# A change to a kernel

A Trainium2 kernel in raw Bass. Each change is traced through the code before it is run; then its result is given, and at the end why.

## The inputs

From the reference program:

~~~python
D_MODEL = 1024
BATCH = 1
SEQ = 256
DEPTH = 2
N_MIXERS = 2
HEAD_DIM = 64
MEM_LEN = 256
MEM_HEADS = 4
MIX_HEADS = D_MODEL // HEAD_DIM - MEM_HEADS
SWA_Q_HEADS = MIX_HEADS
SWA_KV_HEADS = MIX_HEADS // 4
WINDOW = 128
BLOCK = 128
DIFF_HEADS = MIX_HEADS // 2
DIFF_V_DIM = 2 * HEAD_DIM
N_EXPERTS = 64
TOP_K = 8
N_GROUPS = 8
TOPK_GROUPS = 4
EXPERT_HIDDEN = D_MODEL // 4
SHARED_HIDDEN = D_MODEL // 4
ROUTED_SCALE = 2.5
MOE_BLOCK = 256
DN_ALPHA = (2.0 * DEPTH) ** 0.25
DN_BETA = (8.0 * DEPTH) ** -0.25
LN_EPS = 1e-5
NEG = -1e30
kernel_name = 'hybrid_swa_sink_diffattn_memxattn_moe_deepnorm'
_drawn_inputs = setup_inputs
def setup_inputs(seed: int = 0) -> dict:
    key = jax.random.key(seed)
    ks = jax.random.split(key, 24)
    D = D_MODEL
    n_a = (DEPTH + 1) // 2
    n_b = DEPTH // 2
    sd = D ** -0.5
    nrm = lambda k, shape, scale: jax.random.normal(k, shape, jnp.float32) * scale
    qa, kva = SWA_Q_HEADS * HEAD_DIM, SWA_KV_HEADS * HEAD_DIM
    qb, vb = DIFF_HEADS * 2 * HEAD_DIM, DIFF_HEADS * DIFF_V_DIM
    mq = MEM_HEADS * HEAD_DIM
    w_in_a = jnp.concatenate([nrm(ks[0], (n_a, D, qa + kva), sd),
                              nrm(ks[1], (n_a, D, kva), sd * DN_BETA),
                              nrm(ks[2], (n_a, D, mq), sd)], axis=-1)
    w_in_b = jnp.concatenate([nrm(ks[3], (n_b, D, 2 * qb), sd),
                              nrm(ks[4], (n_b, D, vb), sd * DN_BETA),
                              nrm(ks[5], (n_b, D, mq), sd)], axis=-1)
    w_mem_kv = jnp.concatenate([nrm(ks[6], (DEPTH, D, mq), sd),
                                nrm(ks[7], (DEPTH, D, mq), sd * DN_BETA)], axis=-1)
    return {
        'x': nrm(ks[8], (BATCH, SEQ, D), 1.0),
        'mem': nrm(ks[9], (BATCH, MEM_LEN, D), 1.0),
        'w_in_a': w_in_a,
        'sinks': nrm(ks[10], (n_a, SWA_Q_HEADS), 0.5),
        'w_in_b': w_in_b,
        'lambda_qk': nrm(ks[11], (n_b, 4, HEAD_DIM), 0.1),
        'subln_g': 1.0 + nrm(ks[12], (n_b, DIFF_V_DIM), 0.02),
        'w_mem_kv': w_mem_kv,
        'w_out': nrm(ks[13], (DEPTH, D, D), sd * DN_BETA),
        'ln_g': 1.0 + nrm(ks[14], (DEPTH, 2, D), 0.02),
        'ln_b': nrm(ks[15], (DEPTH, 2, D), 0.02),
        'w_router': nrm(ks[16], (DEPTH, D, N_EXPERTS), sd),
        'router_bias': nrm(ks[17], (DEPTH, N_EXPERTS), 0.01),
        'w_gate': nrm(ks[18], (DEPTH, N_EXPERTS, D, EXPERT_HIDDEN), sd),
        'w_up': nrm(ks[19], (DEPTH, N_EXPERTS, D, EXPERT_HIDDEN), sd),
        'w_down': nrm(ks[20], (DEPTH, N_EXPERTS, EXPERT_HIDDEN, D), EXPERT_HIDDEN ** -0.5 * DN_BETA),
        'w_shared_gate': nrm(ks[21], (DEPTH, D, SHARED_HIDDEN), sd),
        'w_shared_up': nrm(ks[22], (DEPTH, D, SHARED_HIDDEN), sd),
        'w_shared_down': nrm(ks[23], (DEPTH, SHARED_HIDDEN, D), SHARED_HIDDEN ** -0.5 * DN_BETA),
    }
def setup_inputs(seed=0):
    import zlib
    import numpy as np
    out = dict(_drawn_inputs(seed))
    spreads = {}
    factors = {'sinks': 2.99, 'subln_g': 3.894}
    for name, (base, spread) in spreads.items():
        noise = np.random.default_rng([zlib.crc32(name.encode()), seed]).standard_normal(out[name].shape)
        drawn = base * np.exp(spread * noise) if base else spread * noise
        out[name] = __import__('jax').numpy.asarray(drawn.astype(out[name].dtype))
    for name, factor in factors.items():
        out[name] = (out[name] * factor).astype(out[name].dtype)
    return out
~~~

## The kernel

This version passes the check below. Parts that the changes do not touch are left out, as marked.

~~~python
import math
from contextlib import ExitStack
import numpy as np
import concourse.bass as bass
from concourse import mybir
F32 = mybir.dt.float32
BF16 = mybir.dt.bfloat16
F32R = mybir.dt.float32r
I32 = mybir.dt.int32
ALU = mybir.AluOpType
ACT = mybir.ActivationFunctionType
AX_X = mybir.AxisListType.X
P = 128
D = 1024
# ... lines 15 to 17 left out
DEPTH = 2
# ... lines 19 to 22 left out
NE = 64
NGROUP = 8
PER_GROUP = NE // NGROUP
TOPK_GROUPS = 4
HID = D // 4
ROUTED_SCALE = 2.5
# ... lines 29 to 33 left out
KT = D // P
TT = SEQ // P
# ... lines 36 to 40 left out
PAIRS = NE // 2
UNROLL = RING // 2
MATRIX = KT * HID
REGION = 6
# ... lines 45 to 53 left out
BIG = 1.0e30
NBUF = 4
BATCH = 4
# ... lines 57 to 66 left out
def build_trunk(nc, x_in, xT_in, memT_in, w_in_a, sinks, w_in_b, lambda_qk, subln_g, w_mem_kv, w_out, ln_g, ln_b,
# ... lines 68 to 82 left out
    products = [[j for j, job in enumerate(jobs[l]) if has_product(l, job)] for l in range(DEPTH)]
    plan = [
# ... lines 85 to 97 stand in the diff
    for l in range(DEPTH):
        for name, who, where in plan[l]:
            G[l, name] = len(readers)
# ... lines 101 to 110 stand in the diff
    assert NE % RING == 0
    with ExitStack() as ctx:
        def sb(name, shape, dt=F32):
            return ctx.enter_context(nc.sbuf_tensor(name, shape, dt))
        named = {}
        def sem(name):
# ... lines 117 to 123 stand in the diff
        memT = sb("memT", [P, KT, MEM])
        acc = sb("acc", [P, TT, D])
        lnrow = sb("lnrow", [P, 2, D])
# ... lines 127 to 130 left out
        def over(name, shape, at, dt=F32):
# ... lines 132 to 149 left out
        sgs = work[:, 3584:4096].rearrange("p (t n) -> p t n", t=TT)
        hsrow = work[:, 7680:8192].rearrange("p (t n) -> p t n", t=TT)
# ... lines 152 to 162 left out
        ones = sb("ones", [P, P], BF16)
        zeros = sb("zeros", [P, 512], BF16)
        before = sb("before", [P, P], BF16)
# ... lines 166 to 171 left out
        lower = sb("lower", [P, NGROUP, NGROUP])
        sinkrow = sb("sinkrow", [P, MIX_HEADS])
        biasrow = sb("biasrow", [P, DEPTH, NE])
# ... lines 175 to 182 left out
        rstd = sb("rstd", [P, TT, 1])
# ... lines 184 to 190 stand in the diff
        top2 = sb("top2", [P, TT, NGROUP, 8])
        gsc = sb("gsc", [P, TT, NGROUP])
        cmp1 = sb("cmp1", [P, TT, NGROUP, NGROUP])
        cmp2 = sb("cmp2", [P, TT, NGROUP, NGROUP])
        grank = sb("grank", [P, TT, NGROUP])
        gmask = sb("gmask", [P, TT, NGROUP])
        goff = sb("goff", [P, TT, NGROUP])
        top8 = sb("top8", [P, TT, 8])
        chosen = sb("chosen", [P, TT, NE], BF16)
        gparts = sb("gparts", [P, TT, NE, 3], BF16)
# ... lines 201 to 203 left out
        gsum = sb("gsum", [P, TT])
        grec = sb("grec", [P, TT])
        rank = sb("rank", [P, TT, NE])
        cmax = sb("cmax", [P, 1])
# ... lines 208 to 210 left out
        banks = [ctx.enter_context(nc.psum_tensor(f"bank{i}", [P, 512], F32)) for i in range(8)]
        yb = banks[0:2]
        sums = banks[4:8]
        up_bank, gate_bank = banks[2], banks[3]
        gather_bank = (0, 1, 2, 0, 1, 2, 0, 2)
# ... lines 216 to 222 stand in the diff
        def by_row_pair(w):
            return w.rearrange("(p f) n -> p f n", f=FT)
        def item_loads(it):
            l, name = it
            at = place_of[it]
            if name == "memkv":
# ... lines 229 to 235 stand in the diff
                kv, qm = kv_view(), by_k(matrices(at + 2))
                half = KT // 2
                kv_in = by_k(w_in_a[:, 0:KT * KV_COLS])
# ... lines 239 to 248 left out
        def matrices(first, n=1):
            return ring[:, first * MATRIX:(first + n) * MATRIX]
        def by_k(a):
            return a.rearrange("p (k n) -> p k n", k=KT)
# ... lines 253 to 256 left out
        def gate_view(b, e):
            return by_k(matrices(matrix_at(b, e, 0)))
        def up_view(b, e):
# ... lines 260 to 267 stand in the diff
        def last_group(it):
            l, name = it
            return G[l, {"memkv": "vm", "in0": "q2" if l == 0 else "q5", "in1": "qm" if l == 0 else "k5", "in2": "vd", "in3": "qm",
# ... lines 271 to 281 left out
        def used(sp, it):
            if it[1] == "shared":
                sp.wait_ge(sem(f"shared_gu_{it[0]}"), TT)
# ... lines 285 to 292 left out
        def evacuated(eng, g):
            eng.wait_ge(sem("read_by_" + readers[g]), readers[:g + 1].count(readers[g]))
        def bank_free(pe, g):
            earlier = [o for o in range(g) if bank_no[o] == bank_no[g]]
            if earlier:
                evacuated(pe, earlier[-1])
        def filled(eng, g):
            eng.wait_ge(sem("group"), g + 1)
        def bank_of(g, n, width):
            return bank_at(g)[:, 0:n * width].rearrange("p (a b) -> p a b", a=n)
        def bank_at(g):
            return banks[bank_no[g]]
# ... lines 305 to 323 left out
            return row.rearrange("p (k m) -> p k m", k=KT)
# ... lines 325 to 332 stand in the diff
            for h in range(2):
                ks = slice(h * half, (h + 1) * half)
                sp.dma_start(xT[:, ks, :], xT_in[:, ks, :]).then_inc(sem(f"xT_in{h}"), 16)
            def load_part(it, part):
                dst, src = item_loads(it)[part]
                sp.dma_start(dst, src).then_inc(sem(f"landed_{it[1]}_{part}"), 16)
# ... lines 339 to 353 left out
            def expert(l, i, k, part):
                b, e = k // 2, k % 2
                src = pair_rows(l, part, i, b)[:, :, e, :].rearrange("a p n -> (a p) n")
                sp.dma_start(matrices(matrix_at(b, e, part)), src).then_inc(sem(f"{landed_name[part]}{k}_{l}"), 16)
            def pair(l, i, b, part):
                if part > 0:
                    sp.sem_inc(sem(f"{landed_name[part]}{2 * b + 1}_{l}"), 16)
                src = pair_rows(l, part, i, b).rearrange("a p e n -> (a p) (e n)")
                sp.dma_start(matrices(matrix_at(b, 0, part), 2), src).then_inc(sem(f"{landed_name[part]}{2 * b}_{l}"), 16)
# ... lines 363 to 372 left out
            def last_down(l, units):
                sp.wait_ge(sem(f"down_done_{l}"), 2 * units)
                for half in range(2):
                    for e in range(2):
                        c = UNROLL + e
                        cols = slice(half * 512, half * 512 + 512)
# ... lines 379 to 403 left out
            def load_up_apart(l):
                sp.dma_start(up_apart, by_k(w_up[l, 0, :, 0, :])).then_inc(sem(f"up_apart_{l}"), 16)
            def keep(l, part, e):
# ... lines 407 to 416 stand in the diff
                    sp.dma_start(dst, src).then_inc(sem("rows"), 16)
# ... lines 418 to 420 left out
            def row_pair(n):
                for i, w in enumerate((ln_g, ln_b)):
                    sp.dma_start(lnrow[:, i, :], w[n // 2, n % 2:n % 2 + 1, :].broadcast_to([P, D])).then_inc(sem(f"lnrow{n}"), 16)
            extra = None
            for l in range(DEPTH):
                for it in pre[l]:
                    if it[1] in before_it[l]:
                        used(sp, (l, before_it[l][it[1]]))
                    elif l > 0:
                        of_pair = 0 if place_of[it] >= REGION else 1
                        sp.wait_ge(sem(f"down_done_{l - 1}"), extra * NE + (NE - RING + 2 * of_pair + 2))
# ... lines 432 to 441 left out
                    if it == (0, "out0"):
                        load_rows(0)
                        for i, w in enumerate((ln_g, ln_b)):
                            sp.dma_start(lnrow[:, i, :], w[0, 0:1, :].broadcast_to([P, D])).then_inc(sem("lnrow0"), 16)
                        load_x()
                        pair(0, 0, 0, 2)
# ... lines 448 to 456 stand in the diff
                            keep(l, 0, e)
# ... lines 458 to 470 left out
                if l == 0:
                    next_up(0)
                    expert(0, 0, 1, 1)
# ... lines 474 to 484 stand in the diff
                if l == 1:
                    filled(sp, G[l, "vm"])
                    keep(l, 2, 1)
                filled(sp, G[l, "xr1"] + 1)
                sp.wait_ge(sem("xhi"), TT * (l + 1))
# ... lines 490 to 500 stand in the diff
                expert(l, 1, 1, 1)
# ... lines 502 to 533 left out
                with sp.If(extra > 0):
                    with sp.Fori(0, extra) as r:
                        before = r * PAIRS + (PAIRS - UNROLL)
# ... lines 537 to 561 left out
            def store(t, cols):
                sp.dma_start(out[0, t * P:(t + 1) * P, cols], x[:, t, cols]).then_inc(sem("out"), 16)
            for t in range(TT - 1):
                sp.wait_ge(sem("normed"), 2 * TT * DEPTH - TT + t + 1)
# ... lines 566 to 568 left out
            sp.wait_ge(sem("normed"), 2 * TT * DEPTH)
            store(TT - 1, slice(D // 2, D))
            sp.wait_ge(sem("out"), 16 * (TT + 1))
        @block.gpsimd
        def _(pool):
            made = sem("const")
            n = 0
            def step(ins):
                nonlocal n
                n += 1
                ins.then_inc(made, 1)
                pool.wait_ge(made, n)
            step(pool.memset(ident[:], 0.0))
            step(pool.affine_select(out=ident[:], in_=ident[:], compare_op=ALU.not_equal, fill=1.0, base=0,
                                    pattern=[[-1, P]], channel_multiplier=1))
            step(pool.tensor_copy(ident_bf[:], ident[:]))
            step(pool.memset(ones[:], 1.0))
            step(pool.affine_select(out=before[:], in_=ones[:], compare_op=ALU.is_gt, fill=0.0, base=0,
# ... lines 587 to 600 left out
            step(pool.affine_select(out=own_block[:], in_=own_block[:], compare_op=ALU.is_ge, fill=0.0, base=TILE_SLOTS - 1,
                                    pattern=[[TILE_SLOTS, 2 * TT], [0, 3]], channel_multiplier=-1))
            step(pool.memset(lower[:], 1.0))
            step(pool.affine_select(out=lower[:], in_=lower[:], compare_op=ALU.is_gt, fill=0.0, base=0,
                                    pattern=[[1, NGROUP], [-1, NGROUP]], channel_multiplier=0))
            step(pool.memset(eps[:], LN_EPS))
            assert n == CONSTS
            for l in range(DEPTH):
                base = 0 if l == 0 else len(jobs[0])
                def sink(j):
                    kind, h, n, c = jobs[l][j]
# ... lines 612 to 624 left out
                for j in range(len(jobs[l]) + 1):
                    if l == 0 and j + 2 < len(jobs[l]):
                        sink(j + 2)
                    if j >= 1:
# ... lines 629 to 638 left out
                        pool.tensor_scalar(soft[s % NBUF][:, 0:w], prob[s % NBUF][:, 0:w], rden[:, j - 1:j], None, ALU.mult)\
                            .then_inc(sem("softened"), 1)
                t = TT - 1
# ... lines 642 to 647 stand in the diff
                pool.wait_ge(sem(f"down_done_{l}"), extra * (2 * PAIRS) + (2 * RES_PAIR + 2))
                for t in range(TT):
                    hi, lo = (by_chunk(xhalf[:, part, t, :].bitcast(F32)) for part in range(2))
                    pool.tensor_tensor(by_column(x[:, t, :]), hi, lo, ALU.add).then_inc(sem("x_back"), 1)
        @block.tensor
        def _(pe):
# ... lines 654 to 658 left out
            pe.wait_ge(sem("const"), IDENT)
            def turn_rows(src, g, t, half):
# ... lines 661 to 663 left out
                last.then_inc(sem("group"), 1)
# ... lines 665 to 668 left out
            def product(dst, pairs):
                for n, (a, b) in enumerate(pairs):
                    last = pe.matmul(dst, a, b, start=(n == 0), stop=(n == len(pairs) - 1))
                return last
            def chunks(w, c0, m, moving):
                return [(w[:, k, c0:c0 + m], moving[:, k, :]) for k in range(KT)]
            def rows(stationary, t, w, c0, n):
                return [(stationary[:, k, t * P:(t + 1) * P], w[:, k, c0:c0 + n]) for k in range(KT)]
            for l in range(DEPTH):
# ... lines 678 to 686 left out
                        mm.then_inc(sem("group"), 1)
# ... lines 688 to 698 left out
                        mm.then_inc(sem("group"), 1)
# ... lines 700 to 717 left out
                            last.then_inc(sem("group"), 1)
# ... lines 719 to 733 left out
                                last.then_inc(sem("group"), 1)
# ... lines 735 to 738 left out
                    last.then_inc(sem("group"), 1)
# ... lines 740 to 869 left out
                def values(pair):
# ... lines 871 to 880 left out
                    for t in range(nt):
                        for i, j in enumerate(pair):
                            kind, h, n, c = jobs[l][j]
                            dst, probs = value_at(l, j), softT[(m0 + i) % BATCH][:, t, :]
# ... lines 885 to 917 left out
                else:
                    g = G[l, "heads"]
                    def turn_heads(n):
# ... lines 921 to 925 left out
                        last.then_inc(sem("group"), 1)
# ... lines 927 to 941 left out
                    out_part(3, (0, 1))
# ... lines 943 to 958 stand in the diff
                    pe.wait_ge(sem(f"shared_hT_{l}"), r * TT + (t + 1))
# ... lines 960 to 962 left out
                def shared_down(q, r):
# ... lines 964 to 966 left out
                    for f in range(FT):
                        pe.matmul(sums[q][:], hsT[:, f, t * P:(t + 1) * P], shared_wd[:, f, half * 512:half * 512 + 512],
# ... lines 969 to 1001 stand in the diff
                    return sem(f"{name}_{l}")
                def chunk_out(O, c):
                    pe.wait_ge(s_(("xg_act", "xg_dve")[c % 2]), 4 * O + c // 2 + 2)
                def gather(O, backs, bank_of_chunk=gather_bank):
                    pe.wait_ge(s_("hot8_ready"), O + 1)
                    for k in range(KT):
                        earlier = [c for c in range(k) if bank_of_chunk[c] == bank_of_chunk[k]]
                        if earlier:
# ... lines 1010 to 1017 stand in the diff
                            pe.wait_ge(s_("back_ready"), backs + 1)
                            pe.wait_ge(s_("gcol_ready"), backs + 1)
# ... lines 1020 to 1023 left out
                def turn_back(U, e, b):
# ... lines 1025 to 1029 left out
                    pe.transpose(banks[1][:, 0:64].bitcast(BF16), hots, ident_bf[:]).then_inc(s_("hot_used"), 1)
# ... lines 1031 to 1036 left out
                def gate(U, O, j, rs, kept, first):
# ... lines 1038 to 1137 left out
                def unit(r, o, j, place=3, last=False, kept=False, kept_before=False, shared=None):
                    O = r * OCTETS + o
# ... lines 1140 to 1167 left out
                pe.wait_ge(sem("xlo"), TT * (l + 1))
# ... lines 1169 to 1175 stand in the diff
                    with pe.Fori(1, RES_OCTET) as o:
# ... lines 1177 to 1207 left out
        def _(act):
            read = sem("read_by_A")
# ... lines 1210 to 1212 left out
            def copy(dst, src):
                return act.activation(dst, src, ACT.Copy)
            def scaled(dst, src):
                return act.activation(dst, src, ACT.Copy, scale=SCALE)
            for it, part in (((0, "in1"), 0), ((0, "in1"), 1), ((0, "in0"), 0), ((0, "in0"), 1)):
                dst, src = item_loads(it)[part]
# ... lines 1219 to 1222 left out
            for l in range(DEPTH):
# ... lines 1224 to 1296 left out
                for d in range(last_d + 2):
# ... lines 1298 to 1308 left out
                    if l == 1 and d >= last_d:
                        part = (HEADS_EARLY, HEADS_LATE)[d - last_d]
                        act.wait_ge(sem("headed"), pbase + part.stop + HEADS_BASE)
                        act.activation(hstd[:, part], hsq[:, part], ACT.Sqrt, bias=eps[:], scale=1.0 / (2 * HD)).then_inc(sem("head_std"), 1)
                if l == 1:
                    g = G[l, "heads"] + 1
                    filled(act, g)
                    copy(mixT[:, 2:4, :], bank_of(g, 2, SEQ)).then_inc(read, 1)
                def turned_x(t, n):
                    g = G[l, f"xr{t}"] + n
                    filled(act, g)
                    copy(xT[:, 4 * n:4 * n + 4, t * P:(t + 1) * P], bank_of(g, 4, P)).then_inc(read, 1)
                def x_high(t):
                    act.wait_ge(sem("normed"), 4 * l + t + 1)
                    copy(by_chunk(xhalf[:, 0, t, :]), by_column(x[:, t, :])).then_inc(sem("xhi"), 1)
                norm_std(2 * l, 0)
# ... lines 1325 to 1338 stand in the diff
                def s_(name):
                    return sem(f"{name}_{l}")
                def silu(U):
                    act.wait_ge(s_("gated"), U + 1)
                    act.activation(sg, gate_bank[:, 0:HID], ACT.Silu).then_inc(s_("silu"), 1)
                def hT_out(U, b):
                    act.wait_ge(s_("h_turned"), U + 1)
                    copy(hT[b], hT_bank.rearrange("p (f s) -> p f s", f=FT)).then_inc(s_("hT_ready"), 1)
# ... lines 1347 to 1352 left out
                def y_end(r, U):
                    act.wait_ge(s_("gcol_ready"), U + 2)
                    act.wait_ge(s_("down_done"), 2 * U + 1)
                    act.activation(yhalf[:, 0, 0:512], yb[0][:], ACT.Copy, scale=gcol[:, OCT_PAIRS - 1:OCT_PAIRS]).then_inc(s_("y_first"), 1)
# ... lines 1357 to 1365 left out
                def unit(r, o, j, first=False, last=False, shared=None):
                    O = r * OCTETS + o
# ... lines 1368 to 1412 left out
        def _(dve):
            read = sem("read_by_D")
            link_count = 0
            def link(ins):
                nonlocal link_count
                link_count += 1
                ins.then_inc(sem("dve_link"), 1)
                dve.wait_ge(sem("dve_link"), link_count)
            def copy(dst, src):
                return dve.tensor_copy(dst, src)
# ... lines 1423 to 1426 left out
            def norm(n, src, t, less=False):
# ... lines 1428 to 1436 left out
                for i in range(parts):
                    cols = slice(i * D // parts, (i + 1) * D // parts)
# ... lines 1439 to 1444 left out
            for l in range(DEPTH):
# ... lines 1446 to 1458 left out
                def fillers_out(d):
# ... lines 1460 to 1464 left out
                    else:
# ... lines 1466 to 1472 left out
                        elif d == 5:
                            take(copy, v[:, 0:1, 384:768], "vc", 1, 384)
# ... lines 1475 to 1481 stand in the diff
                    dve.wait_ge(sem("rows"), ROWS[1] * 16)
                    link(dve.tensor_tensor(lamp[:], lamrow[:, 0:4:2, :], lamrow[:, 1:4:2, :], ALU.mult))
                    dve.tensor_reduce(lamv[:, 0:2], lamp[:], AX_X, ALU.add).then_inc(sem("lam_sum"), 1)
# ... lines 1485 to 1491 left out
                def bias(j):
# ... lines 1493 to 1497 left out
                    src, dst = score_at(s, w), score[s % NBUF][:, 0:w]
# ... lines 1499 to 1503 left out
                def maximum(j):
                    kind, h, n, c = jobs[l][j]
                    s, w = base + j, keys_of(jobs[l][j])
                    dst = score[s % NBUF][:, 0:w]
                    dve.wait_ge(sem("score_read"), s + 1)
                    if kind == "self" and l == 0:
                        dve.wait_ge(sem("sink_set"), j + 1)
                        dst = score[s % NBUF][:, 0:w + 1]
# ... lines 1512 to 1552 left out
                for n in range(4):
# ... lines 1554 to 1559 left out
                    dve.scalar_tensor_tensor(out=xs, in0=xs, scalar=ALPHA, in1=bank_at(g)[:], op0=ALU.mult, op1=ALU.add)\
                       .then_inc(read, 1)
# ... lines 1562 to 1566 left out
                    if n == 2:
# ... lines 1568 to 1577 stand in the diff
                dve.sem_inc(sem(f"xg_dve_{l}"), 1)
# ... lines 1579 to 1619 stand in the diff
                def equal(dst, slots, e, n, r):
# ... lines 1621 to 1627 left out
                    equal(hot_tile[b][:], slots_in_tile, e, 2, r).then_inc(s_("hot_ready"), 1)
# ... lines 1629 to 1640 stand in the diff
                evacuated(dve, g)
                link(dve.tensor_reduce(nround[:], more[:], AX_X, ALU.add))
                dve.tensor_copy(nround_i[:, l:l + 1], nround[:]).then_inc(sem(f"routed_{l}"), 1)
# ... lines 1644 to 1661 stand in the diff
                        dve.wait_ge(s_("gathered"), KT * O + k + 2)
                        copy(by_expert(xg[:, k, :]), by_tile(banks[bank_of_chunk[k]])).then_inc(s_("xg_dve"), 1)
# ... lines 1664 to 1668 left out
                def hidden(U):
                    dve.wait_ge(s_("silu"), U + 1)
                    dve.wait_ge(s_("hidden"), U + 1)
                    dve.tensor_tensor(hidrow, sg, up_bank[:, 0:HID], ALU.mult).then_inc(s_("h_ready"), 1)
# ... lines 1673 to 1688 left out
                def unit(r, o, j, first=False, last=False):
                    O = r * OCTETS + o
# ... lines 1691 to 1739 left out
def laid_out(inputs):
# ... lines 1741 to 1743 left out
    a["memT"] = mem.T.reshape(P, KT, MEM)
    a["w_in_a"] = np.concatenate(run_of(wa, (768, 1152, 1408)) + run_of(wa, (0, 256, 512, 768)), axis=1)
# ... lines 1746 to 1751 stand in the diff
_INS = ["x", "xT", "memT", "w_in_a", "sinks", "w_in_b", "lambda_qk", "subln_g", "w_mem_kv", "w_out", "ln_g", "ln_b", "w_router",
        "router_bias", "w_gate", "w_up", "w_down", "w_shared_gate", "w_shared_up", "w_shared_down"]
# ... lines 1754 to 1766 left out
~~~

## The check

Each version is built for the chip and then run in the instruction-level simulator with its race detector on. The run must end, and the outputs must be finite and agree with the reference within bounds. A version can fail by a data race, a semaphore race, a deadlock, NaN or inf, wrong values, a read of memory that it has not written, or a refusal by the build. The simulator fills memory that was never written with NaN and refuses most reads of bytes that still belong to an earlier tile.

## Change 1, to the kernel above

~~~diff
--- before.py
+++ after.py
@@ -85,13 +85,13 @@
         [("k0", "A", (0,)), ("k1", "D", (1,)), ("v", "D", (2,)), ("q0", "A", (3,)),
          ("q1", "D", (0,)), ("q2", "A", (1,)), ("qm", "A", (0,)), ("km", "D", (1,)), ("vm", "A", (0,)),
          ("y0", "D", (1,)), ("y1", "D", (0,)), ("y2", "D", (4,)), ("xr0", "AA", (2, 3)), ("y3", "D", (5,)),
-         ("xr1", "DD", (0, 1)), ("logit", "A", (2,)), ("rank", "D", (2,))],
+         ("logit0", "A", (3,)), ("xr1", "DA", (0, 1)), ("logit1", "A", (0,)), ("rank", "D", (2,))],
         [("km", "D", (0,)), ("x", "DADA", (2, 3, 4, 5)), ("vm", "A", (1,)), ("k0", "D", (0,)), ("qm", "A", (2,)),
          ("q0", "A", (1,)), ("k1", "D", (0,)), ("va", "A", (1,)), ("vb", "D", (0,)), ("q1", "A", (1,)),
          ("k4", "D", (0,)), ("q4", "A", (1,)), ("vc", "D", (0,)), ("vd", "A", (1,)), ("k5", "D", (0,)), ("q5", "A", (1,)),
          ("heads", "DAD", (2, 6, 3)),
          ("y0", "D", (0,)), ("y1", "D", (1,)), ("y2", "D", (4,)), ("xr0", "AA", (2, 3)), ("y3", "D", (5,)),
-         ("xr1", "DD", (0, 1)), ("logit", "A", (2,)), ("rank", "D", (2,))],
+         ("logit0", "A", (3,)), ("xr1", "DA", (0, 1)), ("logit1", "A", (0,)), ("rank", "D", (2,))],
     ]
     HEADS_BASE = len(products[1]) - TT * DIFF_HEADS
     G, readers, bank_no = {}, "", []
@@ -101,10 +101,10 @@
             readers += who
             bank_no += where
     first_place = [
-        {"in1": 0, "in0": 3, "memkv": 6, "out0": 8, "shared": 3, "out1": 0},
+        {"in1": 0, "in0": 3, "memkv": 6, "out0": 8, "out1": 3, "shared": 0},
         {"memkv": 6, "in1": 9, "in0": 0, "in3": 8, "in2": 3, "out0": 6, "out1": 3, "shared": 0},
     ]
-    before_it = [{"shared": "in0", "out1": "in1"}, {"out0": "memkv", "out1": "in2", "shared": "in0"}]
+    before_it = [{"out1": "in0", "shared": "in1"}, {"out0": "memkv", "out1": "in2", "shared": "in0"}]
     pre = [[(l, name) for name in first_place[l]] for l in range(DEPTH)]
     place_of = {(l, name): first_place[l][name] for l in range(DEPTH) for name in first_place[l]}
     pair_place = (REGION, 0)
@@ -117,7 +117,10 @@
             if name not in named:
                 named[name] = ctx.enter_context(nc.semaphore(name))
             return named[name]
-        ring = sb("ring", [P, 2 * REGION * MATRIX])
+        store = sb("store", [P, KT * NE + 2 * REGION * MATRIX])
+        wr = store[:, 0:KT * NE].rearrange("p (k n) -> p k n", k=KT)
+        ring = store[:, KT * NE:]
+        router_gate = store[:, 0:KT * (NE + HID)].rearrange("p (c k n) -> p c k n", k=KT, n=NE)
         home = sb("home", [P, 2, KT * HID])
         x = sb("x", [P, TT, D])
         xT = sb("xT", [P, KT, SEQ])
@@ -184,7 +187,6 @@
         hsq, hstd, hrstd = (lamrow[:, i, 0:12] for i in range(3))
         square = work[:, 8706:8834]
         passed = work[:, 5120:6144]
-        wr = sb("wr", [P, KT, NE])
         route = sb("route", [P, 4, TT, NE])
         rsc, aff, sel, gate = (route[:, i] for i in range(4))
         hsT = route[:].rearrange("p (f i) t e -> p f (i t e)", f=FT)
@@ -216,7 +218,9 @@
         first_gather_bank = (0, 2, 1, 3, 0, 1, 2, 0)
         yend_bank = (yb[1][:, 0:256], gate_bank[:, 0:256])
         hT_bank = up_bank[:, HID:HID + FT * P]
-        shared_gu = ((banks[3][:, 0:HID], banks[3][:, HID:2 * HID]), (banks[0][:, 0:HID], banks[1][:, 0:HID]))
+        shared_gate = (banks[3][:, NE:NE + HID], banks[0][:, NE:NE + HID])
+        shared_up = (banks[2][:, 0:HID], banks[1][:, 0:HID])
+        rank_columns = [slice(HID + i * TT * NE, HID + (i + 1) * TT * NE) for i in range(2)]
         shared_hT = gate_bank[:, HID:HID + FT * P]
         def by_row_run(w):
             return w.rearrange("(p k) n -> p k n", k=KT)
@@ -229,7 +233,7 @@
                 parts = [(by_k(matrices(at + j)), by_k(w_mem_kv[l, j])) for j in range(2)]
                 return parts if l == 1 else [(matrices(at, 2), w_mem_kv[l].rearrange("j p n -> p j n"))]
             if name == "shared":
-                return [(shared_view(l, j), by_row_run(w[l])) for j, w in enumerate((ws_gate, ws_up))]
+                return [(matrices(at), ws_gate[l]), (by_k(matrices(at + 1)), by_row_run(ws_up[l]))]
             if name[:3] == "out":
                 return [(matrices(at, 2), w_out[l, int(name[3])])]
             if it == (0, "in1"):
@@ -260,8 +264,6 @@
             return by_k(matrices(matrix_at(b, e, 1)))
         def down_view(b, e):
             return by_f(matrices(matrix_at(b, e, 2)))
-        def shared_view(l, j):
-            return by_k(matrices(place_of[l, "shared"] + j))
         def item_view(it, n):
             first = place_of[it] * MATRIX
             return ring[:, first:first + KT * n].rearrange("p (k n) -> p k n", k=KT)
@@ -325,8 +327,9 @@
         block = ctx.enter_context(nc.Block())
         IDENT = 2
         CONSTS = 15
+        GATE_STEPS = 6
         ROWS = (2, 5)
-        WARM = 9
+        WARM = 17
         @block.sync
         def _(sp):
             half = KT // 2
@@ -407,10 +410,10 @@
                 w = (w_gate, w_up, w_down)[part][l, RES_PAIR, :, e, :]
                 sp.dma_start(resident_view(part, e), by_f(w) if part == 2 else by_k(w)).then_inc(sem(f"kept_{part}{e}_{l}"), 16)
             rows = [[(biasrow[:], router_bias.rearrange("(o a) b -> o a b", o=1).broadcast_to([P, DEPTH, NE])),
-                     (wr[:], by_row_run(w_router[0]))],
+                     (wr, by_row_run(w_router[0]))],
                     [(lamrow[:], lambda_qk[0].rearrange("(o a) b -> o a b", o=1).broadcast_to([P, 4, HD])),
                      (sublnrow[:], subln_g.broadcast_to([P, 2 * HD])),
-                     (wr[:], by_row_run(w_router[1]))]]
+                     (wr, by_row_run(w_router[1]))]]
             assert tuple(sum(len(some) for some in rows[:l + 1]) for l in range(DEPTH)) == ROWS
             def load_rows(l):
                 for dst, src in rows[l]:
@@ -448,9 +451,9 @@
                     if it == (1, "in2"):
                         used(sp, (1, "in3"))
                         next_up(1)
-                    if it == (l, ("shared", "out1")[l]):
+                    if it == (l, "out1"):
                         next_down(l)
-                    if it == (l, ("out1", "shared")[l]):
+                    if it == (l, "shared"):
                         expert(l, 0, 2, 1)
                     if it[1] == ("out0", "in2")[l]:
                         for e in range(2):
@@ -474,11 +477,8 @@
                 else:
                     pair(1, 0, 0, 0)
                 used(sp, (l, "out1"))
-                if l == 0:
-                    pair(0, 0, 1, 0)
-                else:
-                    expert(1, 0, 3, 1)
-                    expert(1, 0, 2, 2)
+                expert(l, 0, 3, 1)
+                expert(l, 0, 2, 2)
                 sp.wait_ge(sem("normed"), 2 * TT * l + TT)
                 load_up_apart(l)
                 keep(l, 1, 0)
@@ -490,11 +490,7 @@
                 sp.wait_ge(sem("xlo"), TT * (l + 1))
                 keep(l, 2, 0)
                 used(sp, (l, "shared"))
-                if l == 0:
-                    expert(0, 0, 3, 1)
-                    expert(0, 0, 2, 2)
-                else:
-                    pair(1, 0, 1, 0)
+                pair(l, 0, 1, 0)
                 keep(l, 1, 1)
                 reload_gate(l, 1, 1, 0)
                 sp.wait_ge(sem(f"hidden_{l}"), 1)
@@ -642,6 +638,14 @@
                 pool.wait_ge(sem("xhi"), TT * l + t + 1)
                 pool.tensor_tensor(by_chunk(xhalf[:, 1, t, :]), by_column(x[:, t, :]), by_chunk(xhalf[:, 0, t, :].bitcast(F32)),
                                    ALU.subtract).then_inc(sem("xlo"), 1)
+                pool.wait_ge(sem(f"gate_sums_{l}"), 1)
+                for t in range(TT):
+                    step(pool.tensor_scalar(gate[:, t, :], gate[:, t, :], grec[:, t:t + 1], None, ALU.mult))
+                gp = [gparts[:, :, :, i] for i in range(3)]
+                step(pool.tensor_copy(gp[0], gate[:]))
+                step(pool.tensor_tensor(gate[:], gate[:], gp[0], ALU.subtract))
+                step(pool.tensor_copy(gp[1], gate[:]))
+                step(pool.tensor_tensor(gp[2], gate[:], gp[1], ALU.subtract))
                 pool.wait_ge(sem("xlo"), TT * (l + 1))
                 pool.wait_ge(sem(f"routed_{l}"), 1)
                 extra = pool.value_load(nround_i[0:1, l:l + 1], min_val=0, max_val=3)
@@ -943,16 +947,21 @@
                     turn_x(l, "xr0", 4 * l, 0, 0)
                     out_part(3, (2, 3, 4, 5))
                 it = (l, "shared")
-                wgu = [shared_view(l, j) for j in range(2)]
-                def shared_part(t, j, ks=range(KT)):
+                wup = by_k(matrices(place_of[it] + 1))
+                def up_shared(t, ks=range(KT)):
                     for k in ks:
-                        last = pe.matmul(shared_gu[t][j], xT[:, k, t * P:(t + 1) * P], wgu[j][:, k, :],
-                                         start=(k == 0), stop=(k == KT - 1))
-                    return last
-                def logits(t):
-                    for n in range(2):
-                        evacuated(pe, G[l, f"xr{t}"] + n)
-                    return product(bank_at(G[l, "logit"])[:, t * NE:(t + 1) * NE], rows(xT, t, wr, 0, NE))
+                        last = pe.matmul(shared_up[t], xT[:, k, t * P:(t + 1) * P], wup[:, k, :], start=(k == 0), stop=(k == KT - 1))
+                    if k == KT - 1:
+                        last.then_inc(sem(f"shared_gu_{l}"), 1)
+                def logits_and_gate(t):
+                    g = G[l, f"logit{t}"]
+                    dst = bank_at(g)[:, 0:NE + HID].rearrange("p (c n) -> p c n", n=NE)
+                    bank_free(pe, g)
+                    for k in range(KT):
+                        if k % 4 == 0:
+                            evacuated(pe, G[l, f"xr{t}"] + k // 4)
+                        last = pe.matmul(dst, xT[:, k, t * P:(t + 1) * P], router_gate[:, :, k, :], start=(k == 0), stop=(k == KT - 1))
+                    last.then_inc(sem("group"), 1)
                 def shared_turn(t, r):
                     pe.wait_ge(sem(f"shared_h_{l}"), TT)
                     pe.wait_ge(sem(f"shared_rest_{l}"), r + 1)
@@ -969,33 +978,26 @@
                                   start=False, stop=False)
                 def open_sum(n):
                     pe.matmul(sums[n][:], zeros[:, 0:P], zeros[:], start=True, stop=False)
-                bank_free(pe, G[l, "logit"])
                 pe.wait_ge(sem("rows"), ROWS[l] * 16)
-                logits(0)
                 landed(pe, it)
-                shared_part(0, 0, range(KT - 2))
+                logits_and_gate(0)
                 evacuated(pe, G[l, "y2"])
                 open_sum(0)
                 open_sum(2)
                 turn_x(l, "xr1", 4 * l, 1, 0)
-                shared_part(0, 0, range(KT - 2, KT))
                 evacuated(pe, G[l, "y3"])
                 open_sum(1)
                 open_sum(3)
-                logits(1).then_inc(sem("group"), 1)
-                shared_part(0, 1).then_inc(sem(f"shared_gu_{l}"), 1)
-                evacuated(pe, G[l, "logit"])
-                shared_part(1, 0).then_inc(sem(f"shared_gated_{l}"), 1)
-                shared_part(1, 1, range(2))
+                logits_and_gate(1)
+                up_shared(0)
+                up_shared(1, range(2))
                 pe.wait_ge(sem("const"), CONSTS)
-                pe.wait_ge(sem("chosen"), l + 1)
+                pe.wait_ge(sem("chosen"), TT * (l + 1))
                 g = G[l, "rank"]
-                bank_free(pe, g)
-                bank = bank_at(g)
                 both = chosen[:].rearrange("p t e -> p (t e)")
-                product(bank[:, 0:TT * NE], [(before[:], both)])
-                product(bank[:, TT * NE:2 * TT * NE], [(ones[:], both)]).then_inc(sem("group"), 1)
-                shared_part(1, 1, range(2, KT)).then_inc(sem(f"shared_gu_{l}"), 1)
+                product(bank_at(g)[:, rank_columns[0]], [(before[:], both)])
+                product(bank_at(g)[:, rank_columns[1]], [(ones[:], both)]).then_inc(sem("group"), 1)
+                up_shared(1, range(2, KT))
                 pe.wait_ge(sem(f"routed_{l}"), 1)
                 rounds = pe.value_load(nround_i[0:1, l:l + 1], min_val=0, max_val=3) + 1
                 def s_(name):
@@ -1010,8 +1012,8 @@
                             chunk_out(O, earlier[-1])
                         if backs is None and k == 0:
                             pe.wait_ge(sem(f"shared_silu_{l}"), TT)
-                        if backs is None and k == 2:
-                            pe.wait_ge(sem(f"shared_h_{l}"), TT)
+                        if backs is None and k in (1, 2):
+                            pe.wait_ge(sem(f"shared_h_{l}"), k)
                         if k == 2 and backs is not None:
                             pe.wait_ge(s_("hT_ready"), backs)
                         if k == 1 and backs is not None:
@@ -1169,7 +1171,7 @@
                 with pe.Fori(0, rounds) as r:
                     gather(r * OCTETS, None, first_gather_bank)
                     chunk_out(r * OCTETS, 5)
-                    pe.wait_ge(s_("gates_set"), 1)
+                    pe.wait_ge(sem("const"), CONSTS + (GATE_STEPS + 1) * l + GATE_STEPS)
                     turn_back(r * PAIRS, 0, 0)
                     for j in range(OCT_PAIRS):
                         unit(r, 0, j, place=j)
@@ -1325,14 +1327,17 @@
                 x_high(0)
                 turned_x(0, 0)
                 turned_x(0, 1)
+                def logit_exp(t):
+                    g = G[l, f"logit{t}"]
+                    filled(act, g)
+                    act.activation(rsc[:, t, :], bank_at(g)[:, 0:NE], ACT.Exp, scale=-1.0).then_inc(read, 1)
                 norm_std(2 * l, 1)
+                logit_exp(0)
+                turned_x(1, 1)
                 x_high(1)
-                g = G[l, "logit"]
-                filled(act, g)
-                act.activation(rsc[:], bank_of(g, TT, NE), ACT.Exp, scale=-1.0).then_inc(read, 1)
+                logit_exp(1)
                 for t in range(TT):
-                    act.wait_ge(sem((f"shared_gu_{l}", f"shared_gated_{l}")[t]), 1)
-                    act.activation(sgs[:, t, :], shared_gu[t][0], ACT.Silu).then_inc(sem(f"shared_silu_{l}"), 1)
+                    act.activation(sgs[:, t, :], shared_gate[t], ACT.Silu).then_inc(sem(f"shared_silu_{l}"), 1)
                 def shared_out(t, r):
                     act.wait_ge(sem(f"shared_turned_{l}"), r * TT + (t + 1))
                     copy(hsT[:, :, t * P:(t + 1) * P], shared_hT.rearrange("p (f s) -> p f s", f=FT)).then_inc(sem(f"shared_hT_{l}"), 1)
@@ -1475,7 +1480,7 @@
                 if l == 0:
                     dve.wait_ge(sem("const"), CONSTS)
                 else:
-                    dve.wait_ge(sem("const"), CONSTS + 1)
+                    dve.wait_ge(sem("const"), CONSTS + GATE_STEPS + 1)
                     future = score[0][:, 0:2 * P]
                     link(dve.tensor_scalar(future, negdist[:], 0.0, MASKED, ALU.is_gt, ALU.mult))
                     link(dve.tensor_tensor(negdist[:], negdist[:], future, ALU.add))
@@ -1568,10 +1573,9 @@
                         dve.wait_ge(sem("xhi"), TT * l + 1)
                         dve.tensor_tensor(by_chunk(xhalf[:, 1, 0, :]), by_column(x[:, 0, :]), by_chunk(xhalf[:, 0, 0, :].bitcast(F32)),
                                           ALU.subtract).then_inc(sem("xlo"), 1)
-                for n in range(2):
-                    g = G[l, "xr1"] + n
-                    filled(dve, g)
-                    copy(xT[:, 4 * n:4 * n + 4, P:2 * P], bank_of(g, 4, P)).then_inc(read, 1)
+                g = G[l, "xr1"]
+                filled(dve, g)
+                copy(xT[:, 0:4, P:2 * P], bank_of(g, 4, P)).then_inc(read, 1)
                 dve.tensor_copy(slot_no[:], iota0[:]).then_inc(sem(f"slots_set_{l}"), 1)
                 dve.sem_inc(sem(f"shared_rest_{l}"), 1)
                 dve.sem_inc(sem(f"gcol_ready_{l}"), 1)
@@ -1579,41 +1583,36 @@
                 dve.sem_inc(sem(f"hot_used_{l}"), 2)
                 dve.sem_inc(sem(f"gathered_{l}"), 1)
                 dve.wait_ge(sem("rows"), ROWS[l] * 16)
-                evacuated(dve, G[l, "logit"])
-                link(dve.tensor_scalar(aff[:], rsc[:], 1.0, None, ALU.add))
-                link(dve.reciprocal(aff[:], aff[:]))
-                link(dve.tensor_tensor(sel[:], aff[:], biasrow[:, l:l + 1, :].broadcast_to([P, TT, NE]), ALU.add))
-                for t in range(TT):
+                def choose(t):
+                    evacuated(dve, G[l, f"logit{t}"])
+                    link(dve.tensor_scalar(aff[:, t, :], rsc[:, t, :], 1.0, None, ALU.add))
+                    link(dve.reciprocal(aff[:, t, :], aff[:, t, :]))
+                    link(dve.tensor_tensor(sel[:, t, :], aff[:, t, :], biasrow[:, l, :], ALU.add))
                     for n in range(NGROUP):
                         last = dve.max(top2[:, t, n, :], sel[:, t, n * PER_GROUP:(n + 1) * PER_GROUP])
-                link(last)
-                link(dve.tensor_tensor(gsc[:], top2[:, :, :, 0], top2[:, :, :, 1], ALU.add))
-                this = gsc[:].rearrange("p t (g o) -> p t g o", o=1).broadcast_to([P, TT, NGROUP, NGROUP])
-                other = gsc[:].rearrange("p t (o g) -> p t o g", o=1).broadcast_to([P, TT, NGROUP, NGROUP])
-                dve.tensor_tensor(cmp1[:], other, this, ALU.is_gt)
-                link(dve.tensor_tensor(cmp2[:], other, this, ALU.is_equal))
-                later = lower[:].rearrange("p (o g) h -> p o g h", o=1).broadcast_to([P, TT, NGROUP, NGROUP])
-                link(dve.tensor_tensor(cmp2[:], cmp2[:], later, ALU.mult))
-                link(dve.tensor_tensor(cmp1[:], cmp1[:], cmp2[:], ALU.add))
-                link(dve.tensor_reduce(grank[:], cmp1[:], AX_X, ALU.add))
-                link(dve.tensor_scalar(gmask[:], grank[:], float(TOPK_GROUPS), None, ALU.is_lt))
-                link(dve.tensor_scalar(goff[:], gmask[:], BIG, -BIG, ALU.mult, ALU.add))
-                def to_members(groups):
-                    return groups.rearrange("p t (g o) -> p t g o", o=1).broadcast_to([P, TT, NGROUP, PER_GROUP])
-                grouped = sel[:].rearrange("p t (g e) -> p t g e", g=NGROUP)
-                link(dve.tensor_tensor(grouped, grouped, to_members(gmask[:]), ALU.mult))
-                link(dve.tensor_tensor(grouped, grouped, to_members(goff[:]), ALU.add))
+                    link(last)
+                    link(dve.tensor_tensor(gsc[:, t, :], top2[:, t, :, 0], top2[:, t, :, 1], ALU.add))
+                    def to_rows(groups, n):
+                        return groups.rearrange("p (g o) -> p g o", o=1).broadcast_to([P, NGROUP, n])
+                    this = to_rows(gsc[:, t, :], NGROUP)
+                    other = gsc[:, t, :].rearrange("p (o g) -> p o g", o=1).broadcast_to([P, NGROUP, NGROUP])
+                    dve.tensor_tensor(cmp1[:, t], other, this, ALU.is_gt)
+                    link(dve.tensor_tensor(cmp2[:, t], other, this, ALU.is_equal))
+                    link(dve.tensor_tensor(cmp2[:, t], cmp2[:, t], lower[:], ALU.mult))
+                    link(dve.tensor_tensor(cmp1[:, t], cmp1[:, t], cmp2[:, t], ALU.add))
+                    link(dve.tensor_reduce(grank[:, t, :], cmp1[:, t], AX_X, ALU.add))
+                    link(dve.tensor_scalar(goff[:, t, :], grank[:, t, :], float(TOPK_GROUPS), -BIG, ALU.is_ge, ALU.mult))
+                    grouped = sel[:, t, :].rearrange("p (g e) -> p g e", g=NGROUP)
+                    link(dve.tensor_tensor(grouped, grouped, to_rows(goff[:, t, :], PER_GROUP), ALU.add))
+                    link(dve.max(top8[:, t, :], sel[:, t, :]))
+                    link(dve.match_replace(rsc[:, t, :], top8[:, t, :], sel[:, t, :], -2.0 * BIG))
+                    dve.tensor_tensor(chosen[:, t, :], rsc[:, t, :], sel[:, t, :], ALU.not_equal).then_inc(sem("chosen"), 1)
                 for t in range(TT):
-                    last = dve.max(top8[:, t, :], sel[:, t, :])
-                link(last)
-                for t in range(TT):
-                    last = dve.match_replace(rsc[:, t, :], top8[:, t, :], sel[:, t, :], -2.0 * BIG)
-                link(last)
-                dve.tensor_tensor(chosen[:], rsc[:], sel[:], ALU.not_equal).then_inc(sem("chosen"), 1)
+                    choose(t)
                 def shared_hidden(t):
                     dve.wait_ge(sem(f"shared_silu_{l}"), t + 1)
                     dve.wait_ge(sem(f"shared_gu_{l}"), t + 1)
-                    dve.tensor_tensor(hsrow[:, t, :], sgs[:, t, :], shared_gu[t][1], ALU.mult)\
+                    dve.tensor_tensor(hsrow[:, t, :], sgs[:, t, :], shared_up[t], ALU.mult)\
                        .then_inc(sem(f"shared_h_{l}"), 1)
                 def s_(name):
                     return sem(f"{name}_{l}")
@@ -1629,12 +1628,14 @@
                 def one_hot8(O, e, r):
                     dve.wait_ge(s_("gathered"), KT * O + 1)
                     equal(hot8[:], slots_in_tile, e, OCTET, r).then_inc(s_("hot8_ready"), 1)
-                dve.wait_ge(sem("chosen"), l + 1)
+                dve.wait_ge(sem("chosen"), TT * (l + 1))
                 shared_hidden(0)
                 g = G[l, "rank"]
                 filled(dve, g)
-                link(dve.scalar_tensor_tensor(out=rank[:], in0=bank_of(g, TT, NE), scalar=1.0, in1=chosen[:], op0=ALU.add, op1=ALU.mult))
-                link(dve.tensor_reduce(cmax[:], bank_at(g)[:, TT * NE:2 * TT * NE], AX_X, ALU.max))
+                places, counts = (bank_at(g)[:, cols] for cols in rank_columns)
+                link(dve.scalar_tensor_tensor(out=rank[:], in0=places.rearrange("p (t e) -> p t e", t=TT), scalar=1.0, in1=chosen[:],
+                                              op0=ALU.add, op1=ALU.mult))
+                link(dve.tensor_reduce(cmax[:], counts, AX_X, ALU.max))
                 for n in range(3):
                     last = dve.tensor_scalar(more[:, n:n + 1], cmax[:], float(TILE_SLOTS * (n + 1)), None, ALU.is_gt)
                 last.then_inc(read, 1)
@@ -1644,18 +1645,11 @@
                 one_hot8(0, 0, 0)
                 dve.wait_ge(sem(f"routed_{l}"), 1)
                 rounds = dve.value_load(nround_i[0:1, l:l + 1], min_val=0, max_val=3) + 1
+                shared_hidden(1)
                 link(dve.tensor_tensor(gate[:], aff[:], chosen[:], ALU.mult))
                 link(dve.tensor_reduce(gsum[:], gate[:], AX_X, ALU.add))
-                link(dve.reciprocal(grec[:], gsum[:]))
-                for t in range(TT):
-                    last = dve.tensor_scalar(gate[:, t, :], gate[:, t, :], grec[:, t:t + 1], ROUTED_SCALE, ALU.mult, ALU.mult)
-                shared_hidden(1)
-                link(last)
-                gp = [gparts[:, :, :, i] for i in range(3)]
-                link(copy(gp[0], gate[:]))
-                link(dve.tensor_tensor(gate[:], gate[:], gp[0], ALU.subtract))
-                link(copy(gp[1], gate[:]))
-                dve.tensor_tensor(gp[2], gate[:], gp[1], ALU.subtract).then_inc(s_("gates_set"), 1)
+                link(dve.tensor_scalar(gsum[:], gsum[:], 1.0 / ROUTED_SCALE, None, ALU.mult))
+                dve.reciprocal(grec[:], gsum[:]).then_inc(sem(f"gate_sums_{l}"), 1)
                 one_hot(0, 0, 0, 0)
                 def gathered(O, bank_of_chunk=gather_bank):
                     for k in range(1, KT, 2):
@@ -1746,6 +1740,7 @@
     a["w_in_b"] = np.concatenate(run_of(wb, (0, 768, 1536, 2304, 2560)), axis=1)
     a["w_mem_kv"] = a["w_mem_kv"].reshape(DEPTH, P, KT, 2, HID).transpose(0, 3, 1, 2, 4).reshape(DEPTH, 2, P, MATRIX)
     a["w_out"] = a["w_out"].reshape(DEPTH, KT, P, 2, 512).transpose(0, 3, 2, 1, 4).reshape(DEPTH, 2, P, KT * 512)
+    a["w_shared_gate"] = a["w_shared_gate"].reshape(DEPTH, P, KT, HID // NE, NE).transpose(0, 1, 3, 2, 4).reshape(DEPTH, P, MATRIX)
     for name in ("w_gate", "w_up", "w_down"):
         a[name] = a[name].reshape(DEPTH, PAIRS, 2, P, MATRIX).transpose(0, 1, 3, 2, 4)
     return {name: np.ascontiguousarray(a[name]) for name in _INS}
~~~

### Trace

1. Hunks in order.
- Plan: `logit` becomes `logit0` (bank 3, A) and `logit1` (bank 0, A). `xr1` becomes "DA". `rank` stays in bank 2, D.
- Layer 0 places: `out1` at 3, `shared` at 0, with matching `before_it`.
- `store` now holds `wr` and `ring`, and `router_gate` is a view over both. The separate `wr` goes.
- PSUM: `shared_gate` is banks 3 and 0, columns 64:320. `shared_up` is banks 2 and 1, columns 0:256. `rank_columns` are 256:384 and 384:512.
- `item_loads` for shared changes and `shared_view` goes. `GATE_STEPS = 6`, `WARM = 17`.
- Sync: layer 0 takes layer 1's order of pair and expert loads.
- Pool: six gate steps on `const` after `gate_sums_l`.
- PE: merged logits and gate product, `up_shared`, and `chosen` at TT*(l+1). The `bank_free` for rank goes, gather waits `shared_h` at k = 1 and 2, and `const` replaces `gates_set`.
- ACT: `logit_exp(t)` and `turned_x(1, 1)`; silu drops its own semaphore wait.
- DVE: `const` count, one xr1 copy, per-tile `choose`, rank views, and a shorter gate tail.
- Host: `w_shared_gate` is permuted.

2. Does `router_gate` address the right weights? The span is 8*(64+256) = 2560 columns, so c = 2560/(8*64) = 5. For c = 0 the offset is k*64+n, which is `wr`. For c = 1..4 it is the first 2048 columns of `ring`, matrix 0, and `place_of[l, "shared"]` is 0 in both layers. The host reshape (P, KT, 4, 64) transposed to (P, 4, KT, 64) gives (c k n) with row p*KT+k, as `by_row_run` gives for the up matrix. The output is 320 fp32 columns in one bank, under 512. The layout holds.

3. Does `def store(t, cols)` clash with the tensor `store`? It is local to the sync function, and `wr` and `ring` are bound outside it. No clash.

4. Ring places in layer 0. `out1` occupies matrices 3 and 4 after `in0` (3..5, last group q2), and `shared` occupies 0 and 1 after `in1` (last group qm). q2 precedes qm in the plan, so the load order follows use order. After `used(out1)`, experts (3, part 1) and (2, part 2) should land at matrices 3 and 4; `pair(l,0,1,0)` goes to 0 and 1 after `shared_gu` reaches 2. PE issues `up_shared(1)` after both gate products, and matmuls complete in program order, so this count also covers the gate matrix. `matrix_at` is not printed, but layer 1 already used this arrangement.

5. Group order. PE emits xr0 (2), y3, logit0, xr1 (2), logit1, rank, which matches the plan. ACT's reads run xr0, xr0, logit0, xr1[1], logit1. DVE's run y3, xr1[0], rank. Each count in `evacuated` therefore names the right reader.

6. Are the banks free for the merged product? For t=0, bank 3 waits for xr0[1] through `bank_free`. For t=1, bank 0 waits for xr1[0]. At k = 4 the wait is for xr1[1], which also frees bank 1 for `up_shared(1)`. Bank 2 held xr0[0], evacuated at t=0, k=0, so `up_shared(0)` may write it. silu reads banks 3 and 0 after the filled wait for logit1; PE is in banks 2 and 1 then. Those accesses are ordered.

7. Is an open accumulation broken? `up_shared(1, range(2))` leaves bank 1 open while rank starts in bank 2. `first_mm` clears only its own bank's bits, as the Trainium skill's PSUM page states. `up_shared(0)` in bank 2 has already stopped, and its data stays. The sums survive.

8. Bank 2 while rank is written. PE:
`pe.wait_ge(sem("chosen"), TT * (l + 1))`, then `product(bank_at(g)[:, rank_columns[0]], ...)` and the second product, writing `banks[2][:, 256:512]`.
DVE:
`dve.wait_ge(sem("chosen"), TT * (l + 1))`, `shared_hidden(0)`, which waits for `shared_silu` 1 and `shared_gu` 1 and reads `shared_up[0]` = `banks[2][:, 0:256]`.
For l = 0 both are released by the same value, chosen = 2. `shared_gu` = 1 came from `up_shared(0)`, before PE's wait. `shared_silu` = 1 depends on logit1, which also precedes it on PE. Does any line make PE wait for `shared_h` 1 before rank? The printed waits between are `const` at CONSTS and `chosen`. The `shared_h` waits stand in `gather` and `shared_turn`, both after rank. Does DVE wait for the rank group first? `filled(dve, g)` comes after `shared_hidden(0)`. Neither side orders the pair.

9. Do disjoint columns save it? The PSUM page says a TensorE write and a VectorE read on one bank and quadrant at once collide even in disjoint columns, with wrong data for the reader, and that guarding must go by bank and quadrant. Both accesses cover all 128 partitions. Before the change `shared_hidden(0)` read bank 3 while rank wrote bank 2. The old silu for t=0 waited for `shared_gu`, with gate and up sharing bank 3, while t=1 had its own `shared_gated` with separate banks. The earlier arrangement kept to whole banks; this pair does not. In layer 1 the same pair meets at chosen = 4.

10. Gather against leftovers. k=0 (bank 0) waits silu 2. k=1 (bank 2) waits `shared_h` 1, and rank was read before `routed`. k=2 (bank 1) waits `shared_h` 2. k=3 (bank 3) follows both silus. `shared_hidden(1)` precedes DVE's gathered copies, so no cycle forms.

11. Gates. gsum/2.5 then reciprocal gives 2.5/gsum, equal to the old scale. Pool's two multiplications plus four splits are 6 steps, all on SBUF. PE waits for 21 at l=0 and 28 at l=1; the latter needs the one extra step between. That step's line is not printed, but the DVE wait at 22 agrees with it. `gate_sums_l` completes after the `gate` reads and is waited for before Pool's first write.

12. Choice. Dropped groups get sel - 1e30, kept ones sel + 0. top8 comes from 32 kept experts, and replacement at -2e30 differs from both. ACT's exp of tile 1 writes `rsc[:, 1]` while DVE handles tile 0, so the bytes are disjoint. Each dependent DVE step is linked. Values agree.

13. Weighing. Layout, ring places, counts and gate arithmetic close. What remains is step 8: DVE's read of `shared_up[0]` and PE's rank write in bank 2, both released by `chosen` with nothing between, in layer 0 first. Columns are disjoint, so the forecast depends on the detector judging by bank. On that footing a PSUM bank conflict is expected as the first failure; otherwise a pass is likely.

Verdict before the run: it fails with a data race (chance of passing: 30 in 100).

### Result

The version failed with a data race.

~~~text
PsumBankConflict: PSUM bank conflict (core 0): DVE READ(bank2) and the earlier PE WRITE(bank2) both use PSUM bank 2, partitions 0-31, and nothing orders them: the earlier instruction is PE instruction #361 and engine DVE is only synchronized with PE instructions through #357.
Prior Instruction I-1812 :  PE Matmult out=[dt.float32@bank2_set+384:[[512, 128], [1, 128]]] in=[dt.bfloat16@chosen_set:[[128, 128], [1, 128]], dt.bfloat16@ones_set:[[128, 128], [1, 128]]] start_tensor_calc=True stop_tensor_calc=True tile_size=(128, 128) tile_position=(0, 0)  update:S[group]++1
Current Instruction I-9071 : DVE TensorTensor wait:S[shared_gu_0]>=1 out=[dt.float32@work_set+7680:[[8960, 128], [1, 256]]] in=[dt.float32@work_set+3584:[[8960, 128], [1, 256]], dt.float32@bank2_set:[[512, 128], [1, 256]]] op=AluOpType.mult  update:S[shared_h_0]++1
~~~

## Trying a fix

Step 8 found it: I-1812 is the second rank product, PE instruction #361, in bank 2 from column 384; I-9071 is `shared_hidden(0)` reading 256 columns there, synchronized only through #357. Placing that read after `filled(dve, g)` supplies the order without another semaphore.

~~~diff
--- before.py
+++ after.py
@@ -1630,7 +1630,7 @@
                     equal(hot8[:], slots_in_tile, e, OCTET, r).then_inc(s_("hot8_ready"), 1)
                 dve.wait_ge(sem("chosen"), TT * (l + 1))
-                shared_hidden(0)
                 g = G[l, "rank"]
                 filled(dve, g)
+                shared_hidden(0)
                 places, counts = (bank_at(g)[:, cols] for cols in rank_columns)
                 link(dve.scalar_tensor_tensor(out=rank[:], in0=places.rearrange("p (t e) -> p t e", t=TT), scalar=1.0, in1=chosen[:],
~~~

The rank wait covers both rank products, so DVE reads bank 2 only afterwards, in both layers. The rank group does not need `shared_h`, so no cycle forms; `gather` still waits for `shared_h` 1 before rewriting bank 2 and 2 before bank 1. No count or space changes. The remaining risk is a later fault hidden by the first, likely in left-out ring loads or round code. A pass is favoured. Chance of passing: 80 in 100.

The patched version failed with a data race.

~~~text
RaceCondition: Single-core race (core 0)
READ(route) without proper synchronization with prior op WRITE(route) which is Pool instruction #78, but this READ is only synchronized with Pool instructions through #76.
Prior Instruction I-1190 :  PL TensorScalarPtr wait:S[gate_sums_0]>=1 out=[dt.float32@route_set+384:[[512, 128], [1, 64]]] in=[dt.float32@route_set+384:[[512, 128], [1, 64]], dt.float32@grec_set:[[2, 128], [1, 1]]] op0=AluOpType.mult reverse0=False op1=AluOpType.bypass reverse1=False apply_transpose=False is_tensor_scalar_addr=False is_scalar_tensor_tensor=False is_tensor_tensor_scan=False negate_second_output=False  update:S[const]++1
Current Instruction I-1194 :  PL TensorCopy wait:S[const]>=3 out=[dt.bfloat16@gparts_set:[[384, 128], [3, 128]]] in=[dt.float32@route_set+384:[[512, 128], [1, 128]]]  update:S[const]++1
~~~

### A second try, on top of the first

The first fault is gone, and one hidden behind it shows. I-1190, Pool instruction #78, is the change's first gate multiplication. It writes `route` columns 384:448 and raises `const`. I-1194 is the third gate step, `step(pool.tensor_copy(gp[0], gate[:]))`. It reads 384:512 but carries only `const` >= 3. Fifteen steps precede these, so the second multiplication's wait should be 17. Thus `n` stood at 1, although `assert n == CONSTS` held earlier; a left-out line of the job loop likely rebinds it, as `sink` unpacks its own `n`. All six waits are therefore met already and order nothing. The counter must be restored before the gate steps. `CONSTS + (GATE_STEPS + 1) * l` gives 15 and 22, matching PE's waits for 21 and 28, and mends both layers' steps.

~~~diff
--- before.py
+++ after.py
@@ -639,4 +639,5 @@
                 pool.tensor_tensor(by_chunk(xhalf[:, 1, t, :]), by_column(x[:, t, :]), by_chunk(xhalf[:, 0, t, :].bitcast(F32)),
                                    ALU.subtract).then_inc(sem("xlo"), 1)
+                n = CONSTS + (GATE_STEPS + 1) * l
                 pool.wait_ge(sem(f"gate_sums_{l}"), 1)
                 for t in range(TT):
~~~

The six waits become 16 to 21 in layer 0 and 23 to 28 in layer 1, so each gate step waits for the one before it. `n` belongs to the Pool function and `step` shares it by `nonlocal`. The main risk is the extra increment, likely raised by a left-out line early in layer 1: elsewhere, a wait would be short or never met. Another hidden fault is possible. A pass remains favoured. Chance of passing: 82 in 100.

The patched version passed the check.

The pass confirms both orders: the bank 2 read after the rank group, and each gate step after the one before. It cures both faults, though not run on a chip. DVE gives up starting `shared_hidden(0)` before the rank products end. That a job-loop line rebinds `n`, and where layer 1's extra increment stands, were guesses at left-out lines. If the first guess holds and the extra increment also goes through `step`, a counter name of its own for `step` would mend that at the root.

## Why change 1 failed

The deciding rule is on the Trainium skill's PSUM page: two engines are to be kept apart by bank and quadrant, not by column. In the starting kernel `shared_hidden(0)` read bank 3 while `rank` was in bank 2, so the missing wait did no harm.

The second fault follows another rule: a wait for at least a count orders a step only if that count cannot be reached without the step before it. Before the change DVE did the gate arithmetic, and `link` counted with `link_count`, a name that no other printed line uses. The change moved the scaling and the splits to Pool's `step`, whose `n` stood at 1 by then; `n` is also a name that printed job code unpacks.

For the first fault a chip would be exposed too: the PSUM page reports status 1004 and wrong data for the reader when the accesses overlap in time. Whether they do here was not run.

The trace in hindsight. The forecast was right about the first failure. Steps 8 and 9 decided it and hold: the waits found on both sides and the bank and quadrant rule. The first message settles the doubt in step 13 about whether the detector judges by bank.

Step 11 fell short. It counted six steps and the totals 21 and 28, which hold, but did not ask whether `n` in `pool.wait_ge(made, n)` still matched `const` when `step` is called after the job loop. Step 13's statement that only step 8 remained was therefore false: the second run failed on this.

Step 4 rested on the unprinted `matrix_at` and step 11 on an unprinted extra `const` increment. The patched version's pass agrees with both, without showing those lines.

To carry over. When a change moves matmul outputs between PSUM banks, list for each access every other engine's read or write in the same bank and quadrants, whatever its columns, and find what orders the two. Two engines released by the same semaphore value are not ordered with each other by that value. When a counting helper is called from a new place, check that its counter still equals the semaphore's count there.
